# A change to a kernel

A Trainium2 kernel in raw Bass. Each change is traced through the code before it is run; then its result is given, and at the end why.

## The inputs

From the reference program:

~~~python
D_MODEL = 1024
BATCH = 1
SEQ = 256
DEPTH = 1
POOL_WINDOWS = (2, 4, 8, 16)
N_POOL_GROUPS = len(POOL_WINDOWS)
POOL_GROUP_DIM = D_MODEL // 8
POOL_WIDTH = N_POOL_GROUPS * POOL_GROUP_DIM
SSD_WIDTH = D_MODEL
SSD_HEAD_DIM = 64
SSD_HEADS = SSD_WIDTH // SSD_HEAD_DIM
SSD_GROUPS = 2
HEADS_PER_GROUP = SSD_HEADS // SSD_GROUPS
SSD_STATE = 128
SSD_CONV = 4
SSD_CHUNK = 128
CONV_DIM = SSD_WIDTH + 2 * SSD_GROUPS * SSD_STATE
MIX_WIDTH = POOL_WIDTH + SSD_WIDTH
IN_PROJ_DIM = POOL_WIDTH + SSD_WIDTH + CONV_DIM + SSD_HEADS
PEER_HEADS = 8
PEER_TOPK = 16
N_KEYS = 128
N_EXPERTS = N_KEYS * N_KEYS
D_KEY = 256
PEER_BLOCK = 128
N_MOD = 6
EPS = 1e-6
CHUNK = 64
LRU_WIDTH = D_MODEL
LRU_HEADS = 8
LRU_HEAD_DIM = LRU_WIDTH // LRU_HEADS
LRU_CONV = 4
LRU_C = 8.0
CONV_WIDTH = D_MODEL
CONV_GROUPS = 8
CONV_K = 3
N_BRANCHES = 2
IN_COLS = 2 * LRU_WIDTH + 3 * CONV_WIDTH + N_BRANCHES * D_MODEL
PEER_NKEYS = 128
PEER_N = PEER_NKEYS * PEER_NKEYS
PEER_DKEY = 256
def setup_inputs(seed=0):
    out = dict(first_inputs(seed))
    for name, value in second_inputs(seed + 1).items():
        if name != "x":
            out[name + "_2"] = value
    return out
def setup_inputs(seed=0):
    import zlib
    import numpy as np
    out = dict(_drawn_inputs(seed))
    spreads = {}
    factors = {'norm_mix': 2.856,
     'norm_ffn': 3.074,
     'pool_b': 3.633,
     'conv_b': 3.037,
     'ssd_norm': 3.465,
     'conv_a_b_2': 2.71,
     'b_a_2': 41.267,
     'b_x_2': 28.609,
     'final_g_2': 23.828,
     'd_skip': 19.202}
    for name, (base, spread) in spreads.items():
        noise = np.random.default_rng([zlib.crc32(name.encode()), seed]).standard_normal(out[name].shape)
        drawn = base * np.exp(spread * noise) if base else spread * noise
        out[name] = __import__('jax').numpy.asarray(drawn.astype(out[name].dtype))
    for name, factor in factors.items():
        out[name] = (out[name] * factor).astype(out[name].dtype)
    return out
~~~

## The kernel

This version passes the check below. Parts that the changes do not touch are left out, as marked.

~~~python
import numpy as np
import concourse.bass as bass
from concourse import mybir
from contextlib import ExitStack
P = 128
D = 1024
KC = D // P
T = 256
# ... lines 9 to 15 stand in the diff
HPG = 8
# ... lines 17 to 20 left out
TAPS_B = 3
PH = 8
LISTS = 2 * PH
# ... lines 24 to 28 left out
RING = 3
BLK = KC * P
LOWEST = -3.0e38
GATE_SCALE = 4096.0
# ... lines 33 to 36 left out
COL = {}
# ... lines 38 to 42 left out
CIDENT, CONES, CMASK, CIOTA = 0, P, 2 * P, 3 * P
NCONST = 4 * P
def decoder_kernel(nc, A, out):
# ... lines 46 to 55 left out
    with ctx:
        def sb(name, shape, dt=fp32):
            return ctx.enter_context(nc.sbuf_tensor(name, shape, dt))
        sems = {}
        def S(name):
            if name not in sems:
# ... lines 62 to 69 stand in the diff
            eng.wait_ge(S("norm_done"), 2 * NORMED.index(tag) + halves)
        def split_ready(eng, tag, halves=2):
            eng.wait_ge(S("h_split"), 2 * SPLITS.index(tag) + halves)
        xT = sb("xT", [P, KC, T])
        h_hi = sb("h_hi", [P, KC, T], fp32r)
        h_lo = sb("h_lo", [P, KC, T], fp32r)
        prm = sb("prm", [P, NCOL])
        cst = sb("cst", [P, NCONST])
        ring = sb("ring", [P, RING, BLK])
# ... lines 79 to 88 left out
        mod = sb("mod", [P, 48])
        cact = sb("cact", [P, 8])
        epsc = sb("epsc", [P, 1])
# ... lines 92 to 97 left out
        ps_all = ctx.enter_context(nc.psum_tensor("ps", [P, 8, 512], fp32))
        PS = [ps_all[:, i, :] for i in range(8)]
# ... lines 100 to 102 left out
        ones = cst[:, CONES:CONES + P]
        mask = cst[:, CMASK:CMASK + P]
        iota = cst[:, CIOTA:CIOTA + P]
        def col(name, i, n=1):
            a = COL[name][0] + i
            return prm[:, a:a + n]
        def region(at, *shape):
            n = int(np.prod(shape))
            v = arena[:, at:at + n]
            if len(shape) == 2:
                return v.rearrange("p (a b) -> p a b", b=shape[1])
            if len(shape) == 3:
                return v.rearrange("p (a b c) -> p a b c", b=shape[1], c=shape[2])
# ... lines 116 to 132 stand in the diff
        xdte = region(2048, D)
# ... lines 134 to 136 left out
        mixT = region(4864, NPOOL + SSD_TILES, T)
        tok = region(12144, 5, HEADS)
        dec = region(8016, 2, T)
# ... lines 140 to 147 stand in the diff
        cand = region(12288, TT, PH, NCAND)
# ... lines 149 to 162 left out
        G = arena[:, :].rearrange("p (i t) -> p i t", t=T)
# ... lines 164 to 187 left out
        ROW_BANKS = (0, 1, 6, 7)
        blocks = []
        def add(label, src, width=BLK, split=None):
            blocks.append((label, src, width, split))
        first = {}
        def mark(label):
            first[label] = len(blocks)
# ... lines 195 to 200 left out
        for j in [*range(12, 24), *range(0, 12)]:
            if j == 0:
                mark("w_dt")
                add("w_in", A["w_dt"], KC * HEADS)
# ... lines 205 to 216 stand in the diff
            return first["w_out"] + W_OUT.index((kind, i))
# ... lines 218 to 256 left out
        for _, _, _, who in blocks:
            split_no.append(n_split)
            n_split += 1 if who else 0
        def slot(n):
            return n % RING
# ... lines 262 to 266 left out
        def wait_parts(eng, n, at=None):
            eng.wait_ge(S(f"low{part_slot(n)}"), more_low(at) + (split_no[n] // RING + 1))
# ... lines 269 to 275 left out
        def make_high(act, m, at=None):
            act.wait_ge(S(f"block_in{slot(m)}"), more_in(at) + 16 * (m // RING + 1))
            if at:
                act.wait_ge(S("block_used"), more(at) + (m - RING + 1))
            elif last_split(m) is not None:
                act.wait_ge(S("block_used"), last_split(m) + 1)
            nc.scalar.activation(ring_hi[:, part_slot(m), :], ring[:, slot(m), :],
                                 ACT.Copy).then_inc(S("high"), 1)
        def make_low(eng, ns, n, at=None):
            eng.wait_ge(S("high"), more(at) + (split_no[n] + 1))
            ns.tensor_tensor(ring_lo[:, part_slot(n), :], ring[:, slot(n), :],
                             ring_hi[:, part_slot(n), :].bitcast(fp32), ALU.subtract)\
                .then_inc(S(f"low{part_slot(n)}"), 1)
        def full(eng, n):
            eng.wait_ge(S(f"block_in{slot(n)}"), 16 * (n // RING + 1))
        block = ctx.enter_context(nc.Block())
        @block.sync
        def _(sp):
            def ada_load(s, k):
                i = ADA_DVE.index(s)
                sp.dma_start(ada_chunks(s, 2 * k, 2), A["w_ada"][s][:, 2 * k * D:2 * (k + 1) * D])\
# ... lines 297 to 303 stand in the diff
            def experts(l):
                def table_load(name, i2, m, at=None):
                    if at:
                        wait_parts(sp, m - RING, at)
# ... lines 308 to 349 left out
                sp.wait_ge(S(f"wf_ready{l}"), PAIRS)
                sp.dma_start(xT[:, :, :], A["x_spill"]).then_inc(S(f"x_back{l}"), 16)
            sp.dma_start(prm[:, :], A["prm"]).then_inc(S("prm_in"), 16)
# ... lines 353 to 365 stand in the diff
                if label == "exp":
# ... lines 367 to 369 left out
                else:
                    load(n, src, width)
                    i = n - first["w_in"] - RING
# ... lines 373 to 379 stand in the diff
                    if n == first["wq0"] + 6 or n == first["wq1"] + 6:
                        l = 0 if n == first["wq0"] + 6 else 1
                        if l == 0:
                            sp.wait_ge(S("w_out_evac"), KC)
# ... lines 384 to 411 stand in the diff
            sp.wait_ge(S("out_done"), 16)
        @block.tensor
        def _(pe):
            mm = nc.tensor.matmul
            def norm_sum(tag, bank=4):
                for c in range(KC):
                    if c % HC == 0:
                        pe.wait_ge(S("sq_ready"), 2 * HALVED.index(tag) + c // HC + 1)
                    last = mm(PS[bank][:, 0:T], ones, sq[:, c, :], start=(c == 0), stop=(c == KC - 1))
                last.then_inc(S("sumsq"), 1)
# ... lines 422 to 430 stand in the diff
                mm(psum, s_lo, m_hi, start=start, stop=False)
                mm(psum, s_hi, m_lo, start=False, stop=False)
                return mm(psum, s_hi, m_hi, start=False, stop=stop)
            def parts(n, a, b):
                return ring_hi[:, part_slot(n), a:b], ring_lo[:, part_slot(n), a:b]
            def split_linear(n, psum, at=None, tag=None, scaled=False, chunk_sem=None, chunk_base=0, half_done=None):
                wait_parts(pe, n, at)
                for c in range(KC):
                    if tag and c % HC == 0:
                        split_ready(pe, tag, c // HC + 1)
                    if chunk_sem:
                        pe.wait_ge(S(chunk_sem), chunk_base + c + 1)
                    move = (xs_hi(c), xs_lo[:, c, :]) if scaled else (h_hi[:, c, :], h_lo[:, c, :])
                    last = product(psum, parts(n, c * P, (c + 1) * P), move, c == 0, c == KC - 1)
# ... lines 445 to 450 stand in the diff
                    last = mm(psum, ring[:, slot(n), c * width:(c + 1) * width], src[:, c, :],
                              start=(c == 0), stop=(c == chunks - 1))
                last.then_inc(S("block_used"), 1)
            pe.wait_ge(S("cst_in"), 16)
            norm_sum("mix")
# ... lines 456 to 462 stand in the diff
            last.then_inc(S("ada_ps"), 1)
            ada(0)
# ... lines 465 to 476 stand in the diff
            for i, (row, c) in enumerate([(2, 0), (2, 1), (4, 0), (4, 1), (5, 0)]):
# ... lines 478 to 480 left out
            pe.wait_ge(S("xbc_ready"), 1)
# ... lines 482 to 487 stand in the diff
                                               xbc[:, (b % 2) * 4 + k, (b // 2) * CH:(b // 2 + 1) * CH], ident)
# ... lines 489 to 506 left out
            def head_rows(h):
                if h >= len(ROW_BANKS):
                    pe.wait_ge(S("dec_ready"), h - len(ROW_BANKS) + 1)
                bank = PS[ROW_BANKS[h % 4]]
# ... lines 511 to 514 left out
                mm(bank[:, T:T + CH], pick_head, dts[:, 4, CH:], start=True, stop=True).then_inc(S("rows_ps"), 1)
            pe.wait_ge(S("xdt_ready"), 4)
            pe.wait_ge(S("w_in_evac"), 25)
# ... lines 518 to 523 stand in the diff
                pe.wait_ge(S("mdec_ready"), h + 1)
                pe.wait_ge(S("cexp_ready"), h + 1)
                if j >= 2 and h % 2 == 0:
                    pe.wait_ge(S("y_evac"), j - 1)
                pair = slice(j * P, (j + 1) * P)
                dst = PS[2 + j % 2][:, (h % 2) * T:(h % 2 + 1) * T]
                mm(dst[:, 0:CH], xdt[:, 0, pair], mdec[:, h % 2, 0:CH], start=True, stop=True)
                mm(dst[:, CH:2 * CH], xdt[:, 1, pair], mdec[:, h % 2, CH:2 * CH], start=True, stop=False)
                mm(dst[:, CH:2 * CH], stT[:, pair], cexp[:, h % 2, :],
# ... lines 533 to 574 stand in the diff
            def square_sum(c, tt, rhs, bank):
                return mm(PS[bank][:, 0:rhs.shape[-1]], sq2[:, c, tt * P:(tt + 1) * P], rhs,
# ... lines 577 to 592 stand in the diff
                    if l == 1 and j == 0:
# ... lines 594 to 739 left out
        def _(act):
            A_ = nc.scalar.activation
            def norm_act(tag, src, sem, vals, bank=4, first_blocks=None):
                for f in range(2):
                    act.wait_ge(S(sem), vals[f])
                    A_(sq[:, f * HC:(f + 1) * HC, :], src[:, f * HC:(f + 1) * HC, :], ACT.Square)\
                        .then_inc(S("sq_ready"), 1)
                if first_blocks is not None:
                    for k in range(RING):
                        make_high(act, first_blocks + k)
                act.wait_ge(S("sumsq"), NORMS.index(tag) + 1)
                A_(rstd, PS[bank][:, 0:T], ACT.Sqrt, bias=epsc[:, 0:1], scale=1.0 / D).then_inc(S("rms"), 1)
# ... lines 752 to 773 left out
            def evac_in(i):
                act.wait_ge(S("block_used"), w_in_block(i) + 1)
                src = PS[i % 3][:, 0:T]
                if i < 12:
                    A_(xbc[:, i, :], src, ACT.Identity, bias=col("conv_b", i),
# ... lines 779 to 785 stand in the diff
                    act.wait_ge(S("block_used"), first["w_dt"] + 1)
                    A_(dts[0:HEADS, 0, :], PS[5][0:HEADS, 0:T], ACT.Identity,
                       bias=prm[0:HEADS, COL["dt_bias"][0]:COL["dt_bias"][0] + 1]).then_inc(S("w_in_evac"), 1)
                    act.wait_ge(S("w_in_evac"), 13)
                    A_(dts[0:HEADS, 1, :], dts[0:HEADS, 0, :], ACT.Abs).then_inc(S("dt_abs"), 1)
# ... lines 791 to 802 left out
                if i == 16:
                    act.wait_ge(S("conv_ready"), 1)
                    A_(xbc[:, :, :], xbc[:, :, :], ACT.Silu).then_inc(S("xbc_ready"), 1)
                if i == 17:
# ... lines 807 to 812 stand in the diff
                    A_(btok[:, :, :], PS[7][:, 2 * P:4 * P].rearrange("p (g n) -> p g n", g=2), ACT.Copy)\
# ... lines 814 to 822 left out
            act.wait_ge(S("st_ps"), 1)
# ... lines 824 to 829 stand in the diff
                    act.wait_ge(S("cexp_ready"), h - 1)
                    act.wait_ge(S("mdec_ready"), h - 1)
                rows = PS[ROW_BANKS[h % 4]]
                A_(ecs[:, h % 2, :], rows[:, T:T + CH], ACT.Exp).then_inc(S("ecs_ready"), 1)
                for c in range(NCH):
# ... lines 835 to 857 stand in the diff
                        A_(qT[:, j, :], PS[j % 4][:, 0:T], ACT.Copy).then_inc(S("q_evac0"), 1)
                    elif j == 1:
                        act.wait_ge(S("root_ms"), 2)
                        A_(roots[:, :, 0:1], roots[:, :, 0:1], ACT.Sqrt).then_inc(S("root_ready"), 1)
# ... lines 862 to 1017 left out
        def _(dve):
            v = nc.vector
            counts = {}
            def link(ins, signal="dve_chain", by=1):
                counts[signal] = counts.get(signal, 0) + by
                ins.then_inc(S(signal), by)
                dve.wait_ge(S(signal), counts[signal])
            TTn, TS, STT = v.tensor_tensor, v.tensor_scalar, v.scalar_tensor_tensor
            def norm_dve(tag, src, dst, scale, shift=None):
                dve.wait_ge(S("rms"), NORMS.index(tag) + 1)
                link(v.reciprocal(rstd, rstd))
                for f in range(2):
                    half = range(f * HC, (f + 1) * HC)
                    for c in half:
                        last = STT(dst[:, c, :], src[:, c, :], scale(c), rstd, ALU.mult, ALU.mult)
                    if shift is not None:
                        link(last)
                        for c in half:
                            last = TS(dst[:, c, :], dst[:, c, :], shift(c), None, ALU.add)
                    link(last, "norm_done")
# ... lines 1038 to 1043 left out
            def ada_chunk(s, c):
                i = ADA_DVE.index(s)
# ... lines 1046 to 1052 stand in the diff
                else:
# ... lines 1054 to 1073 stand in the diff
            TTn(gain[:, :], final_gain, col("norm1", 0, KC), ALU.mult)
# ... lines 1075 to 1087 left out
            for c in range(4, KC):
                ada_chunk(0, c)
# ... lines 1090 to 1102 stand in the diff
                for k in range(TAPS - 1):
# ... lines 1104 to 1132 left out
                                            dts[H16, 3, c * CH:(c + 1) * CH], 0.0, ALU.mult, ALU.add)
# ... lines 1134 to 1139 stand in the diff
            v.tensor_copy(tok[:, 0:2, :], tok_ps[:, 0:2 * HEADS].rearrange("p (a h) -> p a h", a=2))
            TS(tok[:, 2:4, :], tok_ps[:, 2 * HEADS:4 * HEADS].rearrange("p (a h) -> p a h", a=2), -1.0, None, ALU.mult)
            link(v.tensor_copy(tok[:, 4, :], tok_ps[:, 4 * HEADS:5 * HEADS]), "tok_ready")
            for b in range(4):
# ... lines 1144 to 1147 left out
                           tok[:, c, hf * HPG:(hf + 1) * HPG][:, :, None].to_broadcast([P, HPG, HD]), ALU.mult)
# ... lines 1149 to 1154 stand in the diff
                dve.wait_ge(S("y_ps"), 2 * j + 2)
# ... lines 1156 to 1163 left out
            for h in range(HEADS):
# ... lines 1165 to 1170 left out
                dve.wait_ge(S("dec_ready"), h + 1)
# ... lines 1172 to 1198 stand in the diff
            def top16(src, src2, vals, idx, rows, each, pace):
# ... lines 1200 to 1218 left out
            def ffn0_low(c):
                dve.wait_ge(S("part_high"), KC + c + 1)
                STT(h_lo[:, c, :], hT[:, c, :], mod[:, 3 * KC + c:3 * KC + c + 1], h_hi[:, c, :].bitcast(fp32),
                    ALU.add, ALU.subtract).then_inc(S("part_split"), 1)
# ... lines 1223 to 1236 stand in the diff
                    for j in range(RING, LISTS):
# ... lines 1238 to 1560 left out
                    .then_inc(S("xs_split"), 1)
# ... lines 1562 to 1589 stand in the diff
def _columns(v):
    return np.ascontiguousarray(v.reshape(-1, P).T)
def kernel(**inputs):
    import concourse.bacc as bacc
    from concourse.bass_utils import run_bass_kernel_spmd
    I = {k: np.asarray(v) for k, v in inputs.items()}
# ... lines 1596 to 1609 left out
    cst = np.zeros((P, NCONST), f)
    cst[:, CIDENT:CIDENT + P] = np.eye(P)
# ... lines 1612 to 1620 stand in the diff
    keys1 = I["peer_subkeys_2"][0]
# ... lines 1622 to 1627 left out
    def heads(a, x):
        w = np.stack([a, x], axis=1).reshape(2, 4, 2, P, P)
# ... lines 1630 to 1636 stand in the diff
        "w_in": _chunks(w_in[:, :24 * P], P), "w_dt": _chunks(w_in[:, 24 * P:], HEADS)[0],
# ... lines 1638 to 1650 left out
    feed, A = {}, {}
    for name, a in arrays.items():
        a = np.ascontiguousarray(a)
        feed[f"in_{name}"] = a
        A[name] = nc.dram_tensor(f"in_{name}", a.shape, mybir.dt.from_np(a.dtype), kind="ExternalInput").ap()
    out = nc.dram_tensor("out", (P, KC, T), mybir.dt.float32, kind="ExternalOutput").ap()
    for name, shape in (("z0", (NKEYS // 2, P, 512)), ("z1", (NKEYS // 2, P, 512)), ("x_spill", (P, KC, T))):
        A[name] = nc.dram_tensor(f"kept_{name}", shape, mybir.dt.float32, kind="Internal").ap()
# ... lines 1659 to 1662 left out
~~~

## The check

Each version is built for the chip and then run in the instruction-level simulator with its race detector on. The run must end, and the outputs must be finite and agree with the reference within bounds. A version can fail by a data race, a semaphore race, a deadlock, NaN or inf, wrong values, a read of memory that it has not written, or a refusal by the build. The simulator fills memory that was never written with NaN and refuses most reads of bytes that still belong to an earlier tile.

## Change 1, to the kernel above

~~~diff
--- before.py
+++ after.py
@@ -9,7 +9,6 @@
 TT = T // P
 POOL_W = (2, 4, 8, 16)
 NPOOL = len(POOL_W)
-UPAD = max(POOL_W)
 SSD_TILES = 8
 XBC_TILES = 12
 HEADS = 16
@@ -62,8 +61,8 @@
                 sems[name] = ctx.enter_context(nc.semaphore(name))
             return sems[name]
         NORMS = ["mix", "ssd", "ffn0", "fin"]
-        HALVED = ["mix", "ssd", "fin"]
-        NORMED = ["ssd", "mix2", "ffn1", "fin"]
+        HALVED = ["mix", "fin"]
+        NORMED = ["mix2", "ffn1", "fin"]
         SPLITS = ["mix2", "ffn1"]
         HC = KC // 2
         def normed(eng, tag, halves=2):
@@ -116,17 +115,18 @@
             return v
         ADA_DVE = (0, 2, 3, 4, 5)
         ada_direct = region(8192, KC, D)
-        ADA_AT = {0: (0, 4096), 2: (24640, 12288), 3: (0, 8192), 4: (20544, 24640), 5: (8192, 12288)}
+        ADA_AT = {0: (0, 4096), 2: (12288, 24640), 3: (12288, 24640), 4: (0, 8192), 5: (20544, 12288)}
+        ADA_BANK = {0: 7, 2: 5, 3: 7, 4: 7, 5: 7}
+        ADA_COLS = 64
         def ada_chunks(s, c, n=1):
             return region(ADA_AT[s][c // 4] + c % 4 * D, n * D)
         ada_acc = region(16384, 2, D)
         sq = region(18432, KC, T)
         xbc = region(18432, XBC_TILES, T)
-        u_pad = region(21504, NPOOL, UPAD + T)
+        u = region(21504, NPOOL, T)
         zs = region(22592, KC, T)
         xbc_in = region(24640, XBC_TILES, TAPS - 1 + T)
         hT = region(27748, KC, T)
-        inv = region(29796, NPOOL, T)
         dts = region(30820, 6, T)
         rstd = region(32356, T)
         xdt = region(0, NCH, D)
@@ -140,8 +140,10 @@
         mdec = region(8528, 2, T)
         ecs = region(9040, 2, P)
         cexp = region(9296, 2, P)
-        p_sum = (region(10576, NPOOL, UPAD + T), region(6656, NPOOL, UPAD + T))
-        p_mix = region(9552, NPOOL, T)
+        pool_w = region(6656, NPOOL * P)
+        pooled = region(9552, TT, NPOOL * P)
+        band_a = region(10576, NPOOL, T)
+        band_b = region(11600, NPOOL, P)
         qT = region(0, LISTS, T)
         sc = region(4096, TT, LISTS, NKEYS)
         sc2 = region(8192, TT, LISTS, NKEYS)
@@ -205,12 +207,10 @@
             add("w_in", A["w_in"][j], split="dve")
         def w_in_block(i):
             return first["w_in"] + i + (i >= XBC_TILES)
-        mark("pool_w")
-        add("pool_w", A["pool_w"], NPOOL * P)
         mark("w_out")
-        W_OUT = [("pool", 0), ("pool", 1), ("pool", 2), *[("ssd", m) for m in range(6)], ("pool", 3),
-                 ("ssd", 6), ("ssd", 7)]
-        W_OUT_BANK = (0, 1, 2, 3, 4, 5, 0, 1)
+        W_OUT = [*[("pool", i) for i in range(KC // 2)], *[("ssd", m) for m in range(KC)]]
+        POOL_BANK = (4, 5, 0, 1)
+        SSD_BANK = (2, 3, 4, 5, 0, 1, 2, 3)
         for kind, i in W_OUT:
             add("w_out", A[f"w_out_{kind}"][i])
         def w_out_block(kind, i):
@@ -297,7 +297,7 @@
                     .then_inc(S(f"ada_in{i % 2}_{k}"), 16)
             def ada_direct_load(k):
                 sp.dma_start(ada_direct[:, 2 * k:2 * k + 2, :].rearrange("p c n -> p (c n)"),
-                             A["w_ada1"][:, 2 * k * D:2 * (k + 1) * D]).then_inc(S(f"ada1_in{k}"), 16)
+                             A["w_ada1"][:, 2 * k * D:2 * (k + 1) * D]).then_inc(S(f"ada_in1_{k}"), 16)
             def load(n, src, width):
                 wait_slot(sp, n)
                 sp.dma_start(ring[:, slot(n), 0:width], src).then_inc(S(f"block_in{slot(n)}"), 16)
@@ -353,13 +353,12 @@
             sp.dma_start(cst[:, :], A["cst"]).then_inc(S("cst_in"), 16)
             sp.dma_start(xT[:, :, :], A["xT"]).then_inc(S("x_in"), 16)
             for k in range(4):
-                ada_load(0, k)
+                ada_direct_load(k)
                 if k == 3:
                     load(0, *blocks[0][1:3])
-                ada_direct_load(k)
+                ada_load(0, k)
             load(1, *blocks[1][1:3])
             load(2, *blocks[2][1:3])
-            sp.dma_start(inv[:, :, :], A["inv"]).then_inc(S("inv_in"), 16)
             n = RING
             while n < len(blocks):
                 label, src, width, _ = blocks[n]
@@ -373,7 +372,15 @@
                     if i in (9, 11):
                         sp.wait_ge(S("ada_ps"), 1)
                         sp.wait_ge(S("ada_acc"), 1)
-                        ada_load(2, 2 + (i - 9) // 2)
+                        ada_load(2, (i - 9) // 2)
+                    if i == 13:
+                        sp.dma_start(pool_w, A["pool_w"]).then_inc(S("pool_in"), 16)
+                        sp.dma_start(region(10576, NPOOL * (T + P)), A["band"]).then_inc(S("pool_in"), 16)
+                    if i in (15, 17):
+                        if i == 15:
+                            sp.wait_ge(S("conv_ready"), 1)
+                            sp.wait_ge(S("block_used"), first["w_dt"] + 1)
+                        ada_load(2, 2 + (i - 15) // 2)
                     if n == first["w_in2"] + 6:
                         sp.wait_ge(S("ms_ps"), 1)
                         sp.dma_start(wg2, A["w_gates2"].rearrange("a p n -> p a n")).then_inc(S("wg2_in"), 16)
@@ -384,28 +391,22 @@
                         else:
                             sp.wait_ge(S("w_out2_evac"), KC)
                         sp.dma_start(A["x_spill"], xT[:, :, :]).then_inc(S(f"x_out{l}"), 16)
-                    if label == "pool_w":
-                        sp.wait_ge(S("conv_ready"), 1)
-                        sp.wait_ge(S("block_used"), first["w_dt"] + 1)
-                        ada_load(2, 0)
-                        ada_load(2, 1)
                     b = n - first["w_out"]
-                    if label == "w_out" and 3 <= b < 5:
-                        if b == 3:
+                    if label == "w_out" and b == 2:
+                        sp.wait_ge(S("ada_acc"), 2)
+                        for k in range(4):
+                            ada_load(3, k)
+                    if label == "w_out" and b in (6, 7):
+                        if b == 6:
                             sp.wait_ge(S("y_gated"), KC)
                             sp.wait_ge(S("pool_out"), 1)
-                        ada_load(3, 2 * b - 6)
-                        ada_load(3, 2 * b - 5)
-                    if label == "w_out" and 5 <= b < 9:
-                        if b == 5:
-                            sp.wait_ge(S("ada_acc"), 2)
-                        ada_load(4, b - 5)
-                    if label == "w_out" and b in (10, 11):
-                        if b == 10:
+                        ada_load(4, 2 * b - 12)
+                        ada_load(4, 2 * b - 11)
+                    if first["wq0"] < n <= first["wq0"] + 4:
+                        if n == first["wq0"] + 1:
+                            sp.wait_ge(S("w_out_evac"), KC)
                             sp.wait_ge(S("ada_acc"), 3)
-                        ada_load(5, b - 8)
-                    if n in (first["wq0"] + 1, first["wq0"] + 3):
-                        ada_load(5, (n - first["wq0"]) // 2)
+                        ada_load(5, n - first["wq0"] - 1)
                     n += 1
             normed(sp, "fin")
             sp.dma_start(out, hT[:, :, :]).then_inc(S("out_done"), 16)
@@ -422,9 +423,11 @@
             def ada(s):
                 i = ADA_DVE.index(s)
                 pe.wait_ge(S("ada_acc"), i + 1)
+                if i >= 2:
+                    pe.wait_ge(S("mod_ready"), i + 1)
                 for j in range(KC):
-                    last = mm(PS[7][:, s * KC + j:s * KC + j + 1], ada_acc[:, i % 2, j * P:(j + 1) * P],
-                              ones[:, 0:1], start=True, stop=True)
+                    last = mm(PS[ADA_BANK[s]][:, j * ADA_COLS:(j + 1) * ADA_COLS],
+                              ada_acc[:, i % 2, j * P:(j + 1) * P], ones[:, 0:ADA_COLS], start=True, stop=True)
                 last.then_inc(S("ada_ps"), 1)
             def product(psum, stat, move, start, stop):
                 (s_hi, s_lo), (m_hi, m_lo) = stat, move
@@ -445,6 +448,16 @@
                     if half_done and c == HC - 1:
                         last.then_inc(S(half_done), 1)
                 last.then_inc(S("block_used"), 1)
+            def split_pair(n, banks, chunk_sem, chunk_base=0):
+                for k in range(2):
+                    wait_parts(pe, n + k)
+                for c in range(KC):
+                    pe.wait_ge(S(chunk_sem), chunk_base + c + 1)
+                    for k in range(2):
+                        last = product(PS[banks[k]][:, 0:T], parts(n + k, c * P, (c + 1) * P),
+                                       (h_hi[:, c, :], h_lo[:, c, :]), c == 0, c == KC - 1)
+                        if c == KC - 1:
+                            last.then_inc(S("block_used"), 1)
             def linear(n, psum, src, width=P, chunks=KC):
                 full(pe, n)
                 for c in range(chunks):
@@ -456,7 +469,7 @@
             pe.wait_ge(S("cact_ready"), 1)
             for j in range(KC):
                 if j % 2 == 0:
-                    pe.wait_ge(S(f"ada1_in{j // 2}"), 16)
+                    pe.wait_ge(S(f"ada_in1_{j // 2}"), 16)
                 for c in range(KC):
                     last = mm(PS[5 + j // 4][:, j % 4 * P:(j % 4 + 1) * P], ada_direct[:, j, c * P:(c + 1) * P],
                               cact[:, c:c + 1].to_broadcast([P, P]), start=(c == 0), stop=(c == KC - 1))
@@ -465,12 +478,20 @@
             def in_product(i):
                 if i >= 3:
                     pe.wait_ge(S("w_in_evac"), i - 2 + (i - 3 >= XBC_TILES))
-                split_linear(w_in_block(i), PS[i % 3][:, 0:T], chunk_sem="part_split" if i == 0 else None)
-            for i in range(XBC_TILES):
+                split_linear(w_in_block(i), PS[i % 3][:, 0:T])
+            split_pair(w_in_block(0), (0, 1), "part_split")
+            for i in range(2, XBC_TILES):
                 in_product(i)
             linear(first["w_dt"], PS[5][0:HEADS, 0:T], hT, width=HEADS)
-            for i in range(XBC_TILES, XBC_TILES + 8):
+            for i in range(XBC_TILES, XBC_TILES + 7):
                 in_product(i)
+            pe.wait_ge(S("pool_in"), 32)
+            for tt in range(TT):
+                for g in range(NPOOL):
+                    last = mm(PS[3 + tt][:, g * P:(g + 1) * P], u[:, g, tt * P:(tt + 1) * P],
+                              pool_w[:, g * P:(g + 1) * P], start=True, stop=True)
+            last.then_inc(S("pooled_ps"), 1)
+            in_product(XBC_TILES + 7)
             pe.wait_ge(S("acs_ready"), 1)
             pe.wait_ge(S("dte_ready"), 1)
             pe.wait_ge(S("mod_ready"), 2)
@@ -482,6 +503,7 @@
             for g in range(2):
                 last = nc.tensor.transpose(PS[7][:, (2 + g) * P:(3 + g) * P], xbc[:, 8 + g, 0:CH], ident)
             last.then_inc(S("btok_ps"), 1)
+            pe.wait_ge(S("pooled_ready"), 1)
             for b in range(4):
                 for k in range(4):
                     last = nc.tensor.transpose(PS[3 + b][:, k * P:(k + 1) * P],
@@ -518,6 +540,21 @@
             pe.wait_ge(S("cb_ready"), 1)
             for h in range(4):
                 head_rows(h)
+            def pool_rows(m):
+                i = m // 2
+                n = w_out_block("pool", i)
+                if m % 2 == 0:
+                    full(pe, n)
+                if m == 0:
+                    pe.wait_ge(S("pool_out"), 1)
+                elif m in (4, 6):
+                    pe.wait_ge(S("dec_ready"), m // 2 + 11)
+                for c in range(NPOOL):
+                    last = mm(PS[POOL_BANK[i]][:, m % 2 * T:(m % 2 + 1) * T],
+                              ring[:, slot(n), (m % 2 * NPOOL + c) * P:][:, 0:P], mixT[:, c, :],
+                              start=(c == 0), stop=(c == NPOOL - 1))
+                if m % 2 == 1:
+                    last.then_inc(S("block_used"), 1)
             pe.wait_ge(S("st_ready"), 1)
             for h in range(HEADS):
                 g, j = h // HPG, h // 2
@@ -533,42 +570,53 @@
                    start=False, stop=True).then_inc(S("y_ps"), 1)
                 if h + 4 < HEADS:
                     head_rows(h + 4)
+                if h == 1:
+                    ada(2)
                 if h == 3:
-                    n = first["pool_w"]
-                    full(pe, n)
-                    pe.wait_ge(S("pmix_ready"), 1)
+                    pe.wait_ge(S("mod_ready"), 3)
                     for g in range(NPOOL):
-                        last = mm(PS[4 + g // 2][:, (g % 2) * T:(g % 2 + 1) * T],
-                                  ring[:, slot(n), g * P:(g + 1) * P], p_mix[:, g, :], start=True, stop=True)
-                    last.then_inc(S("block_used"), 1)
-            pe.wait_ge(S("pool_out"), 1)
-            for b, (kind, i) in enumerate(W_OUT):
-                n = first["w_out"] + b
-                full(pe, n)
-                if kind == "pool":
-                    for m in (2 * i, 2 * i + 1):
-                        if m >= 6:
-                            pe.wait_ge(S("w_out_evac"), m - 5)
-                        elif m < 2:
-                            pe.wait_ge(S("mdec_ready"), HEADS)
-                        elif m < 4:
-                            pe.wait_ge(S("y_evac"), HEADS // 2)
-                        for c in range(NPOOL):
-                            last = mm(PS[W_OUT_BANK[m]][:, 0:T], ring[:, slot(n), (m % 2 * NPOOL + c) * P:][:, 0:P],
-                                      mixT[:, c, :], start=(c == 0), stop=False)
+                        dst = PS[4 + g // 2][:, (g % 2) * T:(g % 2 + 1) * T]
+                        mm(dst, pooled[:, 0, g * P:(g + 1) * P], band_a[:, g, :], start=True, stop=False)
+                        last = mm(dst[:, P:], pooled[:, 1, g * P:(g + 1) * P], band_b[:, g, :], start=False, stop=True)
+                    last.then_inc(S("band_ps"), 1)
+                if h >= 9:
+                    pool_rows(h - 9)
+                if h == HEADS - 2:
+                    pool_rows(6)
+            pool_rows(7)
+            for c in range(KC):
+                pe.wait_ge(S("chunk_sq"), c + 1)
+                last = mm(PS[6][:, 0:T], ones, sq[:, c, :], start=(c == 0), stop=(c == KC - 1))
+                if c == KC - 1:
+                    last.then_inc(S("sumsq"), 1)
+                pe.wait_ge(S("y_scaled"), c + 1)
+                if c == 0:
+                    full(pe, w_out_block("ssd", 0))
+                last = mm(PS[SSD_BANK[0]][:, 0:T], ring[:, slot(w_out_block("ssd", 0)), c * P:(c + 1) * P], zs[:, c, :],
+                          start=(c == 0), stop=(c == KC - 1))
+            last.then_inc(S("block_used"), 1)
+            def x_square_sum(c):
+                pe.wait_ge(S("chunk_sq"), KC + c + 1)
+                if c == 0:
+                    pe.wait_ge(S("rms"), NORMS.index("ssd") + 1)
+                last = mm(PS[6][:, 0:T], ones, sq[:, c, :], start=(c == 0), stop=(c == KC - 1))
+                if c == KC - 1:
+                    last.then_inc(S("sumsq"), 1)
+            for m in range(1, KC):
+                if m == 1:
+                    pe.wait_ge(S("y_evac"), HEADS // 2)
+                elif m < 6:
+                    pe.wait_ge(S("pool_evac"), 2 * m - 2)
                 else:
-                    for c in range(KC):
-                        if i == 0 and c % HC == 0:
-                            normed(pe, "ssd", c // HC + 1)
-                        last = mm(PS[W_OUT_BANK[i]][:, 0:T], ring[:, slot(n), c * P:(c + 1) * P], mixT[:, NPOOL + c, :],
-                                  start=False, stop=(c == KC - 1))
-                last.then_inc(S("block_used"), 1)
-                if b == 1:
-                    norm_sum("ssd", bank=6)
-                if (kind, i) == ("ssd", 0):
-                    ada(2)
-            ada(3)
+                    pe.wait_ge(S("w_out_evac"), m - 5)
+                linear(w_out_block("ssd", m), PS[SSD_BANK[m]][:, 0:T], zs)
+                if m >= 2:
+                    x_square_sum(m - 2)
+                if m == 4:
+                    ada(3)
+            x_square_sum(KC - 2)
             ada(4)
+            x_square_sum(KC - 1)
             def row_of(bank, col, tt, q):
                 return mm(PS[bank][:, col:col + P], roots[:, tt, q:q + 1].to_broadcast([P, P]), ident,
                           start=True, stop=True)
@@ -577,16 +625,12 @@
                           start=(c == 0), stop=(c == KC - 1))
             def peer(l):
                 if l == 0:
-                    for c in range(KC):
-                        pe.wait_ge(S("ffn0_sq"), c + 1)
-                        last = mm(PS[6][:, 0:T], ones, sq[:, c, :], start=(c == 0), stop=(c == KC - 1))
-                    last.then_inc(S("sumsq"), 1)
-                for j in range(LISTS):
+                    split_pair(first["wq0"], (0, 1), "part_split", KC)
+                for j in range(2 - 2 * l, LISTS):
                     if j >= 4:
                         pe.wait_ge(S(f"q_evac{l}"), j - 3)
                     if l == 0:
-                        split_linear(first["wq0"] + j, PS[j % 4][:, 0:T], chunk_sem="part_split" if j == 0 else None,
-                                     chunk_base=KC)
+                        split_linear(first["wq0"] + j, PS[j % 4][:, 0:T])
                     else:
                         split_linear(first["wq1"] + j, PS[j % 4][:, 0:T], scaled=True,
                                      chunk_sem="xs_split" if j == 0 else None, chunk_base=KC)
@@ -779,7 +823,7 @@
                        scale=col("conv_w", (TAPS - 1) * XBC_TILES + i))
                     A_(xbc_in[:, i, TAPS - 1:], src, ACT.Copy).then_inc(S("w_in_evac"), 1)
                 elif i < 16:
-                    A_(u_pad[:, i - 12, UPAD:], src, ACT.Copy).then_inc(S("w_in_evac"), 1)
+                    A_(u[:, i - 12, :], src, ACT.Copy).then_inc(S("w_in_evac"), 1)
                 else:
                     A_(zs[:, i - 16, :], src, ACT.Silu).then_inc(S("w_in_evac"), 1)
                 if i == 11:
@@ -807,6 +851,10 @@
                     act.wait_ge(S("acs_ready"), 1)
                     A_(dts[0:HEADS, 5, 0:CH], dts[0:HEADS, 4, 0:CH], ACT.Exp, scale=-1.0,
                        bias=dts[0:HEADS, 4, CH - 1:CH]).then_inc(S("dte_ready"), 1)
+                if i == 18:
+                    act.wait_ge(S("pooled_ps"), 1)
+                    A_(pooled[:, 0, :], PS[3][:, :], ACT.Copy)
+                    A_(pooled[:, 1, :], PS[4][:, :], ACT.Copy).then_inc(S("pooled_ready"), 1)
                 if i == 20:
                     act.wait_ge(S("btok_ps"), 1)
                     act.wait_ge(S("tok_ready"), 1)
@@ -824,6 +872,10 @@
             A_(stT[:, 0:512], PS[4][:, :], ACT.Copy)
             A_(stT[:, 512:1024], PS[5][:, :], ACT.Copy).then_inc(S("st_ready"), 1)
             act.wait_ge(S("tok_ready"), 1)
+            def gated(j):
+                act.wait_ge(S("y_gated"), j + 1)
+                A_(sq[:, j, :], mixT[:, NPOOL + j, :], ACT.Square).then_inc(S("chunk_sq"), 1)
+                A_(zs[:, j, :], mixT[:, NPOOL + j, :], ACT.Copy, scale=col("ssd_norm", j)).then_inc(S("y_scaled"), 1)
             for h in range(HEADS):
                 act.wait_ge(S("rows_ps"), h + 1)
                 if h >= 2:
@@ -835,23 +887,30 @@
                     last = A_(dec[:, h % 2, c * CH:(c + 1) * CH], rows[:, c * CH:(c + 1) * CH], ACT.Exp,
                               bias=tok[:, 2 + c, h:h + 1])
                 last.then_inc(S("dec_ready"), 1)
-            norm_act("ssd", mixT[:, NPOOL:, :], "y_gated", (HC, KC), bank=6)
+                if h >= 5 and h % 2 == 1:
+                    gated((h - 5) // 2)
+            gated(KC - 2)
+            gated(KC - 1)
+            act.wait_ge(S("sumsq"), NORMS.index("ssd") + 1)
+            A_(rstd, PS[6][:, 0:T], ACT.Sqrt, bias=epsc[:, 0:1], scale=1.0 / D).then_inc(S("rms"), 1)
             def peer(l, x_sem):
                 gelu = ACT.Gelu if l == 0 else ACT.Gelu_apprx_tanh
                 if l == 0:
-                    for a, b in ((0, 4), (4, 6), (6, 7), (7, 8)):
-                        act.wait_ge(S(x_sem), b)
-                        A_(sq[:, a:b, :], xT[:, a:b, :], ACT.Square).then_inc(S("ffn0_sq"), b - a)
-                    make_high(act, first["wq0"])
-                    make_high(act, first["wq0"] + 1)
+                    for m in range(KC):
+                        if m == KC - 1:
+                            make_high(act, first["wq0"])
+                        act.wait_ge(S("w_out_evac"), m + 1)
+                        A_(sq[:, m, :], xT[:, m, :], ACT.Square).then_inc(S("chunk_sq"), 1)
                     act.wait_ge(S("sumsq"), NORMS.index("ffn0") + 1)
                     A_(rstd, PS[6][:, 0:T], ACT.Sqrt, bias=epsc[:, 0:1], scale=1.0 / D).then_inc(S("rms"), 1)
-                    make_high(act, first["wq0"] + 2)
+                    make_high(act, first["wq0"] + 1)
                     act.wait_ge(S("mod_ready"), 5)
                     for c in range(KC):
-                        act.wait_ge(S("ffn0_made"), c + 1)
+                        act.wait_ge(S("part_made"), KC + c + 1)
                         A_(h_hi[:, c, :], hT[:, c, :], ACT.Identity, bias=mod[:, 3 * KC + c:3 * KC + c + 1])\
                             .then_inc(S("part_high"), 1)
+                        if c == 4:
+                            make_high(act, first["wq0"] + 2)
                 def evac_q(j):
                     if l == 0:
                         act.wait_ge(S("block_used"), first["wq0"] + j + 1)
@@ -1046,7 +1105,7 @@
                 if c == 0 and i >= 2:
                     dve.wait_ge(S("ada_ps"), i)
                 if c % 2 == 0:
-                    dve.wait_ge(S(f"ada_in{i % 2}_{c // 2}"), 16 * (i // 2 + 1))
+                    dve.wait_ge(S(f"ada_in{i % 2}_{c // 2}"), 16 * (i // 2 + 1 + i % 2))
                 acc = ada_acc[:, i % 2, :]
                 if c == 0:
                     link(TS(acc, ada_chunks(s, c), cact[:, c:c + 1], None, ALU.mult))
@@ -1054,20 +1113,19 @@
                     link(STT(acc, ada_chunks(s, c), cact[:, c:c + 1], acc, ALU.mult, ALU.add),
                          "ada_acc" if c == KC - 1 else "dve_chain")
             def ada_out(s):
-                dve.wait_ge(S("ada_ps"), {0: 2, 1: 1, 2: 3, 3: 5, 4: 5, 5: 6}[s])
+                dve.wait_ge(S("ada_ps"), {0: 2, 1: 1, 2: 3, 3: 4, 4: 5, 5: 6}[s])
                 m = mod[:, s * KC:(s + 1) * KC]
                 if s == 1:
                     link(TTn(m.rearrange("p (a b) -> p a b", b=4), ps_all[:, 5:7, ::P],
                              col("b_ada", KC, KC).rearrange("p (a b) -> p a b", b=4), ALU.add), "mod_ready")
                 else:
-                    link(TTn(m, PS[7][:, s * KC:(s + 1) * KC], col("b_ada", s * KC, KC), ALU.add), "mod_ready")
+                    link(TTn(m, PS[ADA_BANK[s]][:, ::ADA_COLS], col("b_ada", s * KC, KC), ALU.add), "mod_ready")
                 if s in (1, 4):
                     link(STT(m, m, 1.0, col("norm_mix" if s == 1 else "norm_ffn", 0, KC), ALU.add, ALU.mult))
             link(v.memset(epsc[:, :], EPS), "eps_ready")
             v.memset(eps2[:, 0:1], EPS)
             v.memset(eps2[:, 1:2], EPS * EPS)
             v.memset(sums_of[:, :, 0:1], 1.0)
-            v.memset(u_pad[:, :, 0:UPAD], 0.0)
             link(v.memset(xbc_in[:, :, 0:TAPS - 1], 0.0), "pads_ready")
             dve.wait_ge(S("prm_in"), 16)
             final_gain = col("norm_final", 0, KC)
@@ -1090,13 +1148,18 @@
             def low_in(i):
                 make_low(dve, v, w_in_block(i))
             low_in(0)
+            low_in(1)
             ada_out(1)
             ada_out(0)
-            for c in range(KC):
-                link(TS(hT[:, c, :], sq[:, c, :], mod[:, KC + c:KC + c + 1], mod[:, c:c + 1], ALU.mult, ALU.add))
-                dve.wait_ge(S("part_high"), c + 1)
-                TTn(h_lo[:, c, :], hT[:, c, :], h_hi[:, c, :].bitcast(fp32), ALU.subtract).then_inc(S("part_split"), 1)
-            low_in(1)
+            for c in range(KC + 1):
+                if c < KC:
+                    TS(hT[:, c, :], sq[:, c, :], mod[:, KC + c:KC + c + 1], mod[:, c:c + 1], ALU.mult, ALU.add)\
+                        .then_inc(S("part_made"), 1)
+                if c > 0:
+                    dve.wait_ge(S("part_high"), c)
+                    dve.wait_ge(S("part_made"), c)
+                    TTn(h_lo[:, c - 1, :], hT[:, c - 1, :], h_hi[:, c - 1, :].bitcast(fp32), ALU.subtract)\
+                        .then_inc(S("part_split"), 1)
             low_in(2)
             def conv_tile(j):
                 dve.wait_ge(S("w_in_evac"), j + 1)
@@ -1134,6 +1197,7 @@
             link(last, "acs_ready")
             for i in range(18, 24):
                 low_in(i)
+                ada_chunk(2, i - 18)
             dve.wait_ge(S("tok_ps"), 1)
             dve.wait_ge(S("btok_ps"), 1)
             tok_ps = PS[7][:, P:P + 5 * HEADS]
@@ -1149,6 +1213,8 @@
                 link(last, "xdt_ready")
             link(TTn(xdte.rearrange("p (h d) -> p h d", d=HD), xdt[:, 0, :].rearrange("p (h d) -> p h d", d=HD),
                      tok[:, 4, :][:, :, None].to_broadcast([P, HEADS, HD]), ALU.mult), "xdte_ready")
+            for c in range(6, KC):
+                ada_chunk(2, c)
             dve.wait_ge(S("btok_ready"), 1)
             dve.wait_ge(S("cb_ready"), 1)
             def y_pair(j):
@@ -1172,27 +1238,36 @@
                 TTn(mdec[:, h % 2, :], dec[:, h % 2, :], cbt[:, g, :], ALU.mult).then_inc(S("mdec_ready"), 1)
                 if h % 2 == 1 and h >= 3:
                     y_pair(h // 2 - 1)
+                if h == 2:
+                    ada_out(2)
                 if h == 8:
-                    dve.wait_ge(S("block_used"), first["pool_w"] + 1)
+                    dve.wait_ge(S("band_ps"), 1)
                     for p in range(NPOOL):
                         last = TS(mixT[:, p, :], PS[4 + p // 2][:, (p % 2) * T:(p % 2 + 1) * T], col("pool_b", p),
                                   col("pool_scale", p), ALU.add, ALU.mult)
                     last.then_inc(S("pool_out"), 1)
             y_pair(HEADS // 2 - 1)
             dve.wait_ge(S("y_gated"), KC)
-            for c in range(HC):
-                ada_chunk(2, c)
-            norm_dve("ssd", mixT[:, NPOOL:, :], mixT[:, NPOOL:, :], lambda c: col("ssd_norm", c))
-            for c in range(HC, KC):
-                ada_chunk(2, c)
-            ada_out(2)
             for m in range(KC):
-                for c in (2 * m % KC, 2 * m % KC + 1):
-                    ada_chunk(3 + m // 4, c)
+                dve.wait_ge(S("block_used"), w_out_block("pool", m // 2) + 1)
+                STT(xT[:, m, :], PS[POOL_BANK[m // 2]][:, m % 2 * T:(m % 2 + 1) * T],
+                    mod[:, 2 * KC + m:2 * KC + m + 1], xT[:, m, :], ALU.mult, ALU.add).then_inc(S("pool_evac"), 1)
+            ada_chunk(3, 0)
+            ada_chunk(3, 1)
+            dve.wait_ge(S("rms"), NORMS.index("ssd") + 1)
+            link(v.reciprocal(rstd, rstd))
+            dve.wait_ge(S("pool_evac"), KC)
+            for m in range(KC):
+                if m == KC - 1:
+                    ada_out(3)
+                    make_low(dve, v, first["wq0"])
                 dve.wait_ge(S("block_used"), w_out_block("ssd", m) + 1)
-                STT(xT[:, m, :], PS[W_OUT_BANK[m]][:, 0:T], mod[:, 2 * KC + m:2 * KC + m + 1], xT[:, m, :],
-                    ALU.mult, ALU.add).then_inc(S("w_out_evac"), 1)
-            ada_out(3)
+                part = hT[:, 6 + m % 2, :]
+                link(STT(part, PS[SSD_BANK[m]][:, 0:T], mod[:, 2 * KC + m:2 * KC + m + 1], rstd, ALU.mult, ALU.mult))
+                TTn(xT[:, m, :], part, xT[:, m, :], ALU.add).then_inc(S("w_out_evac"), 1)
+                for c in (2 * m + 2, 2 * m + 3):
+                    if c < 2 * KC:
+                        ada_chunk(3 + c // KC, c % KC)
             ada_out(4)
             dve.wait_ge(S("w_out_evac"), KC)
             LOW_EVERY = 1.45
@@ -1223,14 +1298,14 @@
             def peer(l, scale, shift):
                 wq = first[f"wq{l}"]
                 if l == 0:
-                    make_low(dve, v, wq)
                     dve.wait_ge(S("rms"), NORMS.index("ffn0") + 1)
                     link(v.reciprocal(rstd, rstd))
                     for c in range(KC):
-                        STT(hT[:, c, :], xT[:, c, :], scale(c), rstd, ALU.mult, ALU.mult).then_inc(S("ffn0_made"), 1)
+                        STT(hT[:, c, :], xT[:, c, :], scale(c), rstd, ALU.mult, ALU.mult).then_inc(S("part_made"), 1)
                         if c >= 2:
                             ffn0_low(c - 2)
-                    make_low(dve, v, wq + 1)
+                        if c == 2:
+                            make_low(dve, v, wq + 1)
                     ffn0_low(KC - 2)
                     ffn0_low(KC - 1)
                     make_low(dve, v, wq + 2)
@@ -1562,28 +1637,6 @@
             dve.wait_ge(S("w_out2_evac"), KC)
             peer(1, lambda c: col("norm2", c), None)
             norm_dve("fin", xT[:, :, :], hT[:, :, :], lambda c: col("final", c))
-        @block.gpsimd
-        def _(pool):
-            pool.wait_ge(S("w_in_evac"), 17)
-            pool.wait_ge(S("ada_ps"), 1)
-            pool.wait_ge(S("inv_in"), 16)
-            g_ = nc.gpsimd
-            n = 0
-            def link(ins):
-                nonlocal n
-                n += 1
-                ins.then_inc(S("pool_chain"), 1)
-                pool.wait_ge(S("pool_chain"), n)
-            for dst in p_sum:
-                last = g_.memset(dst[:, :, 0:UPAD], 0.0)
-            link(last)
-            for k in range(NPOOL):
-                src, dst = u_pad if k == 0 else p_sum[1 - k % 2], p_sum[k % 2]
-                link(g_.tensor_tensor(dst[:, k:, UPAD:], src[:, k:, UPAD:],
-                                      src[:, k:, UPAD - 2 ** k:UPAD - 2 ** k + T], ALU.add))
-                link(g_.tensor_tensor(p_mix[:, k, :], dst[:, k, UPAD:], inv[:, k, :], ALU.mult))
-            g_.tensor_tensor(p_mix[:, :, :], p_mix[:, :, :], u_pad[:, :, UPAD:], ALU.subtract)\
-                .then_inc(S("pmix_ready"), 1)
 def _chunks(w, n):
     k, m = w.shape
     return np.ascontiguousarray(w.reshape(k // P, P, m // n, n).transpose(2, 1, 0, 3)).reshape(m // n, P, -1)
@@ -1612,9 +1665,11 @@
     cst[:, CONES:CONES + P] = 1.0
     cst[:, CMASK:CMASK + P] = np.where(np.arange(P)[:, None] <= np.arange(P)[None, :], 0.0, -1e38)
     cst[:, CIOTA:CIOTA + P] = np.arange(P)
-    inv = np.zeros((P, NPOOL, T), f)
+    band = np.zeros((T, NPOOL, T), f)
+    at, now = np.arange(T)[:, None], np.arange(T)[None, :]
     for g, w in enumerate(POOL_W):
-        inv[:, g] = 1.0 / np.minimum(np.arange(T) + 1, w)
+        band[:, g] = np.where((at <= now) & (at > now - w), 1.0 / np.minimum(now + 1, w), 0.0) - (at == now)
+    band = np.concatenate([band[:P].reshape(P, NPOOL * T), band[P:, :, P:].reshape(P, NPOOL * P)], axis=1)
     w_in = I["w_in"][0]
     w_in2 = I["w_in_2"][0].reshape(D, 7, D)[:, [0, 2, 4, 5, 6, 3, 1]].reshape(D, 7 * D)
     keys0 = np.stack([I["sub_keys1"][0], I["sub_keys2"][0]], axis=1)
@@ -1630,7 +1685,7 @@
         return np.ascontiguousarray(w.transpose(0, 3, 1, 2, 4)).reshape(2, P, BLK)
     arrays = {
         "prm": np.concatenate([prm[n] for n, _ in _COLS], axis=1),
-        "cst": cst, "inv": inv,
+        "cst": cst, "band": band,
         "xT": I["x"][0].T.reshape(KC, P, T).transpose(1, 0, 2),
         "w_ada": I["w_ada"][0].reshape(KC, P, 6, D).transpose(2, 1, 0, 3).reshape(6, P, KC * D),
         "w_ada1": I["w_ada"][0].reshape(KC, P, 6, KC, P)[:, :, 1].transpose(1, 2, 0, 3).reshape(P, KC * D),
~~~

### Trace

1. Hunks in order.
 - `UPAD` goes; `HALVED` and `NORMED` lose "ssd".
 - `ADA_AT` moves, with new `ADA_BANK` and `ADA_COLS`. `u` replaces `u_pad`; `inv`, `p_sum` and `p_mix` give way to `pool_w`, `pooled`, `band_a`, `band_b`.
 - `W_OUT` becomes four pool blocks, then eight ssd blocks, with `POOL_BANK` and `SSD_BANK`.
 - Sync: `ada_in1_k` serves the direct loads too; band and `pool_w` loads; `ada_load` of 2, 3, 4, 5 move.
 - Tensor: 64-column `ada`, `split_pair`, the pooled matmuls, band matmuls, `pool_rows`, and a joint square-sum/ssd-0 loop on banks 6 and 2.
 - Scalar: pooled copies, `gated(j)`, new square steps for ffn0.
 - Vector: `ada_chunk` spread out, `part_made`, `pool_evac`, and a fused `rstd` evacuation.
 - The gpsimd block goes; the host builds `band`.

2. `ada_in1_k`. Direct loads bring it to 16, s=2 to 32, s=4 to 48. The wait is `16 * (i // 2 + 1 + i % 2)`: i=1 gives 32, i=3 gives 48; the even side gives 16, 32, 48 for i=0, 2, 4. Can a later increment meet an earlier wait? s=2 loads follow `ada_ps` ≥ 1; s=3 follows `ada_acc` ≥ 2, which also precedes s=4 in queue order; s=5 follows `ada_acc` ≥ 3. Each earlier wait has passed by then.

3. Arena overlaps. `pool_w` occupies 6656..7168, inside s=0's second half (4096..8192) and later inside `mixT` (4864..7936). The load at i=13 comes after i=9's `ada_acc` ≥ 1, and `mixT` there is written only after later `y_ps`. `pooled` (9552..10576) and band (10576..12112) lie in `ada_direct`, whose readers end at `ada_ps` 1; `tok` starts at 12144. s=2's second half, 24640..28736, covers `xbc_in` and part of `hT`, guarded by `conv_ready` and `w_dt` use. `part` is `hT[:, 6 + m % 2]`, from 29284, clear of s=3's 28736 end. s=4 covers `tok` and 0..4096, but waits `y_gated` KC. These close.

4. Does the sync wait at i=15 block what it waits for? n is 18 and block 18 is loaded first; before the 18..23 loop the vector engine needs at most `low_in(17)`, block 18. `conv_ready` can arrive.

5. Pooled path. `in_product(18)` waits `w_in_evac` 17 = 12 + 1 + 4, so all of `u` is written. Banks 3 and 4 are copied out at evac 18, and `pooled_ready` precedes the transposes into bank 3. In the band matmuls, `band_a` starts all 256 columns and `band_b` adds to columns 128..255; the next group's start clears bits, not finished data, as the Trainium skill's PSUM page has it. Sound.

6. `ada` banks. `ada(2)` at h=1 fills bank 5 after `st_ready`; the vector engine's `ada_out(2)` at h=2 reads it; the tensor engine at h=3 waits `mod_ready` 3 before overwriting. `ada(3)` and `ada(4)` share bank 7, separated by `mod_ready` 4, issued in the vector engine's m=7. No cycle: `ada(3)` needs `ada_acc` 3, reached at m=2.

7. `pool_rows` trips: h=9 gives 0; h=14 gives 5 and, by `if h == HEADS - 2`, 6; h=15 gives 6 again; then 7. Is the repeat harmful? m=6 is even, so no `block_used` is posted; it restarts the same columns of bank 1 with the same operands before anyone reads them. Harmless. Banks 0 and 1 wait `dec_ready` 13 and 14, the last heads there being 12 and 13.

8. Joint loop. Bank `SSD_BANK[0]` is 2. Its earlier content comes from `dst = PS[2 + j % 2]`: bank 2 holds even pairs, the last being j=6 (heads 12 and 13). The reader is the vector engine's `y_pair(6)`, called at h=15 by `y_pair(h // 2 - 1)`.
 Which waits does the tensor engine make before the first write, at c=0?
 - At h=14, j=7: `y_evac` ≥ 6, pairs 0 to 5 only.
 - At h=15: `mdec_ready` ≥ 16 and `cexp_ready` ≥ 16. The vector engine posts `mdec_ready` 16 just before its call of `y_pair(6)`, so this does not cover that read.
 - `pool_rows(6)` waits `dec_ready` 14; `pool_rows(7)` has none of its own.
 - c=0: `chunk_sq` ≥ 1 and `y_scaled` ≥ 1, both posted by `gated(0)` after `y_gated` 1.
 - `full(pe, w_out_block("ssd", 0))`: that load, b=4, needs block b=1 used; the sync wait on `y_gated` KC stands at b=6.

9. Could a later trip order it? c=6 waits for `gated(6)`, hence `y_gated` 7, but six matmuls into `PS[2][:, 0:T]` stand before that. The line `pe.wait_ge(S("y_evac"), HEADS // 2)` is placed under `m == 1`, after ssd 0. Some lines of `y_pair` are left out, but the call follows the `mdec_ready` increment in the printed code, so its PSUM read cannot precede what released the tensor engine. The write at c=0 and the read of pair 6 are unordered. The Trainium skill's PSUM page says same-bank, same-quadrant access by two engines is not arbitrated, and overwritten columns would be lost y values.

10. Bank 6 for the sums: head 14's rows are read before `dec_ready` 15, which precedes `mdec_ready` 15. Closed. `gated(j)` writes `sq[:, j]`, which lies on `xbc[:, j]`, and `zs[:, j]` in place, after `y_gated` j+1; the reading lines of `y_pair` are left out.

11. ffn0 tail. `x_square_sum(0)` waits `rms` 2 before reusing bank 6; `chunk_sq` runs 9..16 behind `w_out_evac`. The scalar engine's `make_high` for wq0 comes before its wait on `w_out_evac` 8, and the vector engine needs it at m=7 before posting 8: no cycle. s=5 over `zs` waits `w_out_evac` KC.

12. Weighing. Counts, space and deadlock checks close. The one open place is bank 2: ssd 0's first matmuls have no wait for `y_evac` 7. Fast timing on the vector engine might hide it in values, but a detector that asks for an ordering should report it. The forecast is a data race on PSUM bank 2 between the tensor engine's write and the vector engine's read of pair 6.

Verdict before the run: it fails with a data race (chance of passing: 17 in 100).

### Result

The version failed with a data race.

~~~text
PsumBankConflict: PSUM bank conflict (core 0): PE WRITE(ps) and the earlier DVE READ(ps) both use PSUM bank 2, partitions 0-31, and nothing orders them: the earlier instruction is DVE instruction #186 and engine PE is only synchronized with DVE instructions through #185.
Prior Instruction I-14408 : DVE TensorScalarPtr wait:S[y_ps]>=14 out=[dt.float32@arena_set+7424:[[32768, 64], [1, 256]]] in=[dt.float32@arena_set+19968:[[32768, 64], [1, 256]], dt.float32@prm_set+146:[[278, 64], [1, 1]], dt.float32@ps_set+1024:[[4096, 64], [1, 256]]] op0=AluOpType.mult reverse0=False op1=AluOpType.add reverse1=False apply_transpose=False is_tensor_scalar_addr=False is_scalar_tensor_tensor=True is_tensor_tensor_scan=False negate_second_output=False 
Current Instruction I-2143 :  PE Matmult wait:S[block_in2]>=160 out=[dt.float32@ps_set+1024:[[4096, 128], [1, 256]]] in=[dt.float32@arena_set+22592:[[32768, 128], [1, 256]], dt.float32@ring_set+2048:[[3072, 128], [1, 128]]] start_tensor_calc=True stop_tensor_calc=False tile_size=(128, 128) tile_position=(0, 0) 
~~~

## Trying a fix

Steps 8 and 9 found this: `Matmult` I-2143 writes `ps_set+1024`, bank 2, as ssd 0 at `c == 0`; DVE #186, waiting `y_ps>=14`, is pair 6's read, while PE is synchronized through #185. Before bank 2's restart, PE needs `y_evac` ≥ 7.

~~~diff
--- before.py
+++ after.py
@@ -592,4 +592,5 @@
                 pe.wait_ge(S("y_scaled"), c + 1)
                 if c == 0:
+                    pe.wait_ge(S("y_evac"), HEADS // 2 - 1)
                     full(pe, w_out_block("ssd", 0))
                 last = mm(PS[SSD_BANK[0]][:, 0:T], ring[:, slot(w_out_block("ssd", 0)), c * P:(c + 1) * P], zs[:, c, :],
~~~

The earlier waits treat `y_evac` as one count per pair, so 7 covers pair 6 in bank 2; bank 3 keeps its wait for 8. `y_pair(6)` needs only `y_ps` 14, already issued, so no cycle arises. The left-out increment likely follows both half-tile reads. The main risk is a later fault that the stop at bank 2 hid, in the `rstd` evacuation, the ada loads or the values. Chance of passing: 80 in 100.

The patched version passed the check.

The check passed, so the added wait orders ssd 0 after pair 6's read in the simulator; the patched version was not run on a chip. It cures the fault. It holds ssd 0's first matmul in bank 2 until `y_evac` reaches 7. The tensor engine's queue is in order, so the square sums from c=1 on stand behind the same wait. The joint loop and the rest of the change stay. The forecast guessed, with "likely", at the left-out line that posts `y_evac`; the pass agrees with it.

## Why change 1 failed

The deciding rule is the check's: two engines' accesses to one PSUM bank and quadrant need an order between them. A chip has no interlock either: the Trainium skill's PSUM page says that such an overlap raises an error and corrupts reads. Neither version was run on a chip, so whether the two accesses would meet there is not known.

In the earlier kernel the output work in bank 2 was protected by `elif m < 4:` with `pe.wait_ge(S("y_evac"), HEADS // 2)`, which asks for all eight pairs.

The trace in hindsight. The forecast was right, and steps 8 and 9 decided it. Step 9's "six matmuls into `PS[2][:, 0:T]` stand before that" holds: c=0 to 5 precede the c=6 wait.

Step 7's point that no `block_used` is posted holds for the repeated even trip, and the patched version keeps that repetition.

The first result shows only the first conflict; the patched version's pass settles the remaining doubts of steps 2 to 7, 10 and 11 for the simulator. Steps 9 and 10 rested partly on the left-out lines of `y_pair`; the message confirms its bank-2 read.

To carry over. When a change moves a matmul into a reused PSUM bank, list the last accesses that other engines make to that bank's quadrants. Check that the first write is ordered after each of them. A signal that the reading engine posts before its read does not give that order.
